# A change to a kernel

A Trainium2 kernel in Tile for eight cores. Each change is traced through the code before it is run; then its result is given, and at the end why.

## The inputs

From the reference program:

~~~python
D_MODEL = 1024
BATCH = 1
SEQ = 512
DEPTH = 2
CTX_LEN = 256
GRID_W = 64
N_BRANCH = 3
BRANCH_W = D_MODEL // 2
RET_HEADS = 4
RET_DK = BRANCH_W // RET_HEADS
DIFF_HEADS = 4
DIFF_DV = BRANCH_W // DIFF_HEADS
DIFF_DQK = DIFF_DV // 2
MLP_GROUPS = 4
MLP_GW = BRANCH_W // MLP_GROUPS
CHUNK = 128
RET_CHUNK = 128
Q_BLOCK = 128
ROPE_BASE = 10000.0
EPS = 1e-6
KV_SIZES = (BRANCH_W, BRANCH_W, BRANCH_W, BRANCH_W)
REST_SIZES = (BRANCH_W,) * 7 + (N_BRANCH * D_MODEL,)
IN_SIZES = KV_SIZES + REST_SIZES
KV_COLS = 4 * BRANCH_W
IN_COLS = KV_COLS + 7 * BRANCH_W + N_BRANCH * D_MODEL
kernel_name = "hybrid_retention_gmlp_diffattn_prefix_dit"
_drawn_inputs = setup_float32
def setup_float32(seed: int = 0) -> dict:
    key = jax.random.key(0)
    ks = jax.random.split(key, 16)
    f32 = jnp.float32
    nrm = jax.random.normal
    x = nrm(ks[0], (BATCH, SEQ, D_MODEL), f32)
    c = nrm(ks[1], (BATCH, D_MODEL), f32)
    ctx = nrm(ks[2], (BATCH, CTX_LEN, D_MODEL), f32)
    c_ctx = nrm(ks[3], (D_MODEL,), f32)
    w_mod = nrm(ks[4], (DEPTH, D_MODEL, 3 * D_MODEL), f32) * (0.5 * D_MODEL ** -0.5)
    b_mod = 0.02 * nrm(ks[5], (DEPTH, 3 * D_MODEL), f32)
    g_pre = 1.0 + 0.05 * nrm(ks[6], (DEPTH, D_MODEL), f32)
    g_post = 1.0 + 0.05 * nrm(ks[7], (DEPTH, D_MODEL), f32)
    w_in = nrm(ks[8], (DEPTH, D_MODEL, IN_COLS), f32) * (D_MODEL ** -0.5)
    base = jnp.log(2.0 ** (5.0 + jnp.arange(RET_HEADS, dtype=f32)) - 1.0)
    ret_decay_logit = base[None, None, :] + 0.1 * nrm(ks[9], (DEPTH, 2, RET_HEADS), f32)
    mlp_w_s = nrm(ks[10], (DEPTH, MLP_GROUPS, CHUNK, CHUNK), f32) * (CHUNK ** -0.5)
    mlp_b_s = 1.0 + 0.1 * nrm(ks[11], (DEPTH, MLP_GROUPS, CHUNK), f32)
    diff_lambda_q = 0.1 * nrm(ks[12], (DEPTH, 2, DIFF_DQK), f32)
    diff_lambda_k = 0.1 * nrm(ks[13], (DEPTH, 2, DIFF_DQK), f32)
    w_branch_out = nrm(ks[14], (DEPTH, N_BRANCH, BRANCH_W, D_MODEL), f32) * (BRANCH_W ** -0.5)
    w_out = nrm(ks[15], (DEPTH, D_MODEL, D_MODEL), f32) * (D_MODEL ** -0.5)
    return {"x": x, "c": c, "ctx": ctx, "c_ctx": c_ctx, "w_mod": w_mod, "b_mod": b_mod,
            "g_pre": g_pre, "g_post": g_post, "w_in": w_in, "ret_decay_logit": ret_decay_logit,
            "mlp_w_s": mlp_w_s, "mlp_b_s": mlp_b_s, "diff_lambda_q": diff_lambda_q,
            "diff_lambda_k": diff_lambda_k, "w_branch_out": w_branch_out, "w_out": w_out}
def setup_float32(seed=0):
    import zlib
    import numpy as np
    out = dict(_drawn_inputs(seed))
    spreads = {}
    factors = {'g_post': 2.762, 'diff_lambda_q': 2.672, 'diff_lambda_k': 8.0}
    for name, (base, spread) in spreads.items():
        noise = np.random.default_rng([zlib.crc32(name.encode()), seed]).standard_normal(out[name].shape)
        drawn = base * np.exp(spread * noise) if base else spread * noise
        out[name] = __import__('jax').numpy.asarray(drawn.astype(out[name].dtype))
    for name, factor in factors.items():
        out[name] = (out[name] * factor).astype(out[name].dtype)
    return out
def setup_inputs():
    return {k: jnp.asarray(v).astype(jnp.bfloat16) for k, v in setup_float32(0).items()}
~~~

## The kernel

This version passes the check below. Parts that the changes do not touch are left out, as marked.

~~~python
import math
import numpy as np
import ml_dtypes
import concourse.bass as bass
from concourse import mybir
from concourse.kernels.custom_comms.operand import get_peer_info
from concourse.libnrt import ArmIdentity
from concourse.replica_groups import logical_to_physical_core_id
BF = mybir.dt.bfloat16
F32 = mybir.dt.float32
ACT = mybir.ActivationFunctionType
OP = mybir.AluOpType
AX = mybir.AxisListType
# ... lines 14 to 33 left out
    rope = np.zeros((2, 128, 4, 384), np.float32)
    rope[:, :, 0, 256:] = 1.0
    rope[:, :, 2, 256:] = 1.0
    sv = np.zeros((2, 128, 8), np.float32)
# ... lines 38 to 43 left out
        sv[s] = np.array([s, 1 - s, 256 + 128 * s, 512 - 128 * s, 128 + 384 * s, 640 - 384 * s, 0, 0])
# ... lines 45 to 49 left out
    diff = (np.arange(256)[None, :] - i[:, None]).astype(np.float32)
    bf = ml_dtypes.bfloat16
    return rope.reshape(2, 128, -1).astype(bf), sv, mats.astype(bf), diff
def kernel(tc, ins, outs):
    nc = tc.nc
    rope_np, sv_np, mats_np, diff_np = _tables()
    rope_d = nc.inline_tensor(rope_np, name="rope_tab")
    sv_d = nc.inline_tensor(sv_np, name="s_tab")
    mats_d = nc.inline_tensor(mats_np, name="mat_tab")
    diff_d = nc.inline_tensor(diff_np, name="diff_tab")
    V, S, G, T = nc.vector, nc.scalar, nc.gpsimd, nc.tensor
# ... lines 61 to 69 left out
    ):
# ... lines 71 to 80 left out
        with tc.manual_schedule(engines={mybir.EngineType.PE, mybir.EngineType.DVE, mybir.EngineType.Activation, mybir.EngineType.Pool, mybir.EngineType.SP}), tc.collective(replica_groups=GROUPS, shared_outs=shared, sems=13) as cc:
            (sem_mod0, sem_mod1, sem_kv0, sem_kv1, sem_st0, sem_st1,
# ... lines 83 to 90 left out
            def group_send(src_of, dst_of, sem):
                for arm, lg, pa in arms():
                    near, far, fmask = [], [], 0
                    for qd in range(4):
                        p = pa(2 * qd + (lg & 1))
                        info = get_peer_info(arm.pa, p)
                        piece = ([src_of(qd)], [bass.Dst(dst_of(lg >> 1), rid=p.rid, pnc=p.pnc, write_sem=sem.sem)])
# ... lines 98 to 120 left out
            def final_fill():
                for arm, lg, pa in arms():
                    if lg:
                        p = pa(lg)
                        for sem in (sem_f0, sem_f1):
                            for _ in range(4):
                                cc.remote_sem_update(sem, pid=p.pnc, routing_id=p.rid, dma_engine_mask=0xFFFF)
            wm = {}
            def load_wm(l):
                wm[l] = wp.tile([128, 8, 384], BF, name="wm", tag="wm")
# ... lines 131 to 171 stand in the diff
                                      reason="few loads in flight")
                chain.append(ins_)
# ... lines 174 to 181 stand in the diff
                wv[l] = wp.tile([128, 8, 2, 128], BF, name="w_v", tag="w_v", bufs=1)
                load_blk(wv[l][:, :, 0, :], l, "rv")
                load_blk(wv[l][:, :, 1, :], l, "dv")
# ... lines 185 to 190 stand in the diff
                for b in ("mu", "mg"):
                    wqk[l][b] = wp.tile([128, 8, 128], BF, name=f"w_{b}", tag=f"w_{b}", bufs=1)
# ... lines 193 to 198 left out
            def load_out(l):
                wbo[l], wou[l] = [], []
                for b in range(3):
                    t = wp.tile([128, 4, 1024], BF, name=f"w_bo{b}", tag=f"w_bo{b}", bufs=1)
                    for h in range(2):
                        throttled(nc.sync.dma_start(
                            out=t[:, 2 * h:2 * h + 2, :],
                            in_=ins["w_branch_out"][l, b].rearrange("(k p) c -> p k c", p=128)[:, 2 * h:2 * h + 2, :]))
                    wbo[l].append(t)
                t = wp.tile([128, 8, 1024], BF, name="w_out", tag="w_out", bufs=1)
                for h in range(4):
                    throttled(nc.sync.dma_start(
# ... lines 211 to 222 stand in the diff
            V.memset(warm[:], 0.0)
            lns = cp.tile([128, 1], F32, name="lns")
            LNS = math.log(128.0 ** -0.5)
            SCL = 128.0 ** -0.5
# ... lines 227 to 231 left out
            def keep_warm(n):
                pw = pp.tile([128, 256], F32, name="pj", tag="pj")
                for _ in range(n):
                    T.matmul(pw[:], lhsT=warm[:, 0:128], rhs=warm[:], start=True, stop=True)
# ... lines 236 to 240 left out
            V.tensor_tensor(labs[:], lab[:], lgx[:], OP.max)
# ... lines 242 to 254 stand in the diff
            V.tensor_scalar(csb[:], cs[:], 0.5, None, OP.mult)
            psc_ = pp.tile([128, 64], BF, name="pj", tag="pj")
            T.transpose(psc_[:, 0:16], csb[:], ident[0:16, 0:16])
            scT = cp.tile([128, 16], BF, name="scT")
# ... lines 259 to 261 left out
            psg_ = pp.tile([128, 64], BF, name="pj", tag="pj")
            T.transpose(psg_[:, 0:38], grow[0:38, :], ident[0:38, 0:38])
            gT = cp.tile([128, 38], F32, name="gT")
            V.tensor_copy(gT[:], psg_[:, 0:38])
            gsx, ggp = {}, {}
            def modulation(l, sem):
                ml = cp.tile([128, 6], F32, name=f"modloc{l}")
                psm = [pp.tile([128, 2], F32, name="pj", tag="pj") for j in range(3)]
                for k in range(8):
# ... lines 271 to 277 stand in the diff
                mv = modall[l][:].rearrange("p r (j v) -> p (r j) v", v=2)
                g = cp.tile([128, 2, 8], F32, name=f"gsx{l}")
# ... lines 280 to 283 left out
            def post_gain(l, mv):
                gg = cp.tile([128, 2, 8], F32, name=f"ggc{l}")
# ... lines 286 to 311 stand in the diff
                sc = cp.tile([128, 16], F32, name=f"msc{l}")
                def col(i):
                    return sc[:, i:i + 1]
# ... lines 315 to 328 left out
                yield
                for jt in range(2):
                    w1 = tp.tile([128, 256], F32, name="mw", tag="mw")
# ... lines 332 to 348 stand in the diff
            rs0 = cp.tile([128, 4], F32, name="rs0")
            for t in (0, 1, 2):
                jk = ap.tile([128, 1024], F32, name="z", tag="z") if t == 1 else ap.tile([128, 1024], BF, name="junk", tag="xnf")
                if t == 1:
                    V.scalar_tensor_tensor(jk[:], xt[:, t, :], 1.0, xt[:, t, :], OP.mult, OP.mult, accum_out=ss0[:, t:t + 1])
                else:
                    S.activation(jk[:], xt[:, t, :], ACT.Square, accum_out=ss0[:, t:t + 1])
            for t in range(3):
                V.tensor_scalar(rs0[:, t:t + 1], ss0[:, t:t + 1], 1.0 / 1024, EPS, OP.mult, OP.add)
# ... lines 358 to 381 stand in the diff
                dprod = tp.tile([128, 256], F32, name="mw", tag="mw")
                G.tensor_tensor(dprod[:], dlam[:, 0, :], dlam[:, 1, :], OP.mult)
                dsum = cp.tile([128, 4], F32, name="dsum")
                V.tensor_reduce(dsum[:], dprod[:].rearrange("p (a b) -> p a b", b=64), AX.X, OP.add)
                dexp = cp.tile([128, 4], F32, name="dexp")
                S.activation(dexp[:], dsum[:], ACT.Exp)
                for l in range(2):
                    V.scalar_tensor_tensor(lam[:, l:l + 1], dexp[:, 2 * l:2 * l + 1], lam_init[l], dexp[:, 2 * l + 1:2 * l + 2], OP.add, OP.subtract)
                yield
            wsT = cp.tile([128, 2, 128], BF, name="wsT")
            def spatial():
                psw = pp.tile([128, 2, 128], BF, name="pj", tag="pj")
                for l in range(2):
# ... lines 395 to 401 stand in the diff
                    while tasks and len(active) < window:
                        active.append(tasks.pop(0))
                    for g in list(active):
                        try:
# ... lines 406 to 418 stand in the diff
                nt = ntile[l]
                kvo = ap.tile([128, 1536], BF, name=f"kvo{l}", tag="kvo")
                rqT = ap.tile([128, 384], BF, name=f"rqT{l}", tag="rqT")
                dqT = ap.tile([128, 384], BF, name=f"dqT{l}", tag="dqT")
                sg = ap.tile([128, 3, 256], BF, name=f"sg{l}", tag="sg")
                mvb = ap.tile([128, 3, 128], BF, name=f"mvb{l}", tag="mvb")
                st = ap.tile([128, nt, 6], F32, name=f"st{l}")
                osend = ap.tile([128, 4, 3, ntok[l]], BF, name=f"osend{l}", tag="osend")
                gsend = ap.tile([128, 4, 6, ntok[l]], BF, name=f"gsend{l}", tag="gsend")
                def proj(ps_, wk, ctx, k0=0, k1=8):
                    n = 384 if ctx else 256
                    for k in range(k0, k1):
                        T.matmul(ps_[:, 0:n], lhsT=wk(k), rhs=h[:, k, 0:n], start=(k == 0), stop=(k == 7))
# ... lines 432 to 446 stand in the diff
                def values(t):
                    ps_ = pp.tile([128, 256], F32, name="pj", tag="pj")
# ... lines 449 to 471 stand in the diff
                    yield
                def spread(fn, src, dst, br):
                    fn(dst[:, :, br, 0:64], src[:, 0:256].rearrange("p (a b) -> p a b", a=4), 0)
                    if full:
                        fn(dst[:, :, br, 64:96], src[:, 256:384].rearrange("p (a b) -> p a b", a=4), 1)
                ug = ap.tile([128, 384], BF, name=f"ug{l}", tag="ug")
                ub = ap.tile([128, 384], BF, name=f"ub{l}", tag="ub")
# ... lines 479 to 494 stand in the diff
                    j = kt % 3
                    rsrc[kt] = (buf[:, j * 128:(j + 1) * 128], buf[:, 768 + 256 * j:896 + 256 * j],
                                buf[:, 384 + j * 128:512 + j * 128], buf[:, 896 + 256 * j:1024 + 256 * j])
                ret_c1, ret_c2 = 1.0 / (128 * 0.25), EPS / 0.25
                on = ap.tile([128, 2, 3, 128], BF, name=f"on{l}", tag="on")
                rss = ap.tile([128, 12], F32, name=f"rss{l}", tag="rss")
                A = ap.tile([128, 6, 256], BF, name=f"A{l}", tag="A")
                Ac = ap.tile([128, 2, 128], BF, name="Ac") if full else None
                def ret_own():
# ... lines 504 to 532 stand in the diff
                    V.tensor_scalar(rss[:, 3 + t:4 + t], rss[:, t:t + 1], ret_c1, ret_c2, OP.mult, OP.add)
                    rsqrt(rss[:, 6 + t:7 + t], rss[:, 3 + t:4 + t], 1)
                    yield
                    V.scalar_tensor_tensor(on[:, 0, t, :], ps_[:], rss[:, 6 + t:7 + t], sg[:, t, 0:128], OP.mult, OP.mult)
# ... lines 537 to 539 left out
                def diff(t):
                    nk = 384 if t < 2 else 128
# ... lines 542 to 558 stand in the diff
                    V.tensor_tensor(pm[0][:, :, 0:nk], pm[0][:, :, 0:nk], pm[1][:, :, 0:nk], OP.subtract)
                    V.tensor_scalar(c(6), c(2), c(2), dc2, OP.mult, OP.mult)
                    yield
                    pst = pp.tile([128, 6, 128], BF, name="pj", tag="pj")
                    kts = list(range(6)) if t < 2 else [2, 5]
# ... lines 564 to 575 stand in the diff
                    V.tensor_scalar(c(8), c(7), dc1, c(6), OP.mult, OP.add)
# ... lines 577 to 581 left out
                def mix():
# ... lines 583 to 589 left out
                    yield
                    pss = pp.tile([128, 384], F32, name="pj", tag="pj")
                    for t in range(nt):
                        T.matmul(pss[:, t * 128:(t + 1) * 128], lhsT=vn[:, t, :], rhs=wsT[:, l, :], start=True, stop=True)
                    yield
                    spb = tp.tile([128, 384], BF, name="spb", tag="spb", bufs=1)
                    V.tensor_tensor(spb[:, 0:nq].rearrange("p (t i) -> p t i", i=128), pss[:, 0:nq].rearrange("p (t i) -> p t i", i=128),
                                    bs[:, l, :].unsqueeze(1).to_broadcast([128, nt, 128]), OP.add)
                    spread(lambda d, s_, i: V.scalar_tensor_tensor(
                        d, s_, 0.5, ug[:, 256 * i:256 * i + (128 if i else 256)].rearrange("p (a b) -> p a b", a=4), OP.mult, OP.mult),
                        spb, osend, 1)
# ... lines 601 to 614 stand in the diff
                        for t in range(nt):
                            T.transpose(pst[:, t * 128:(t + 1) * 128], on[:, i, t, :], ident)
                        if i:
# ... lines 618 to 637 stand in the diff
                n = ntok[l]
                yT = ap.tile([128, 2, 4, n], BF, name=f"yT{l}", tag="yT")
                P = ap.tile([128, 8, 384], BF, name=f"P{l}", tag="hT")[:].rearrange("p k t -> p (k t)")[:, 0:24 * n].rearrange("p (a b t) -> p a b t", a=4, b=6)
# ... lines 641 to 645 left out
                                two = pp.tile([128, 2, 512], F32, name="sc", tag="sc", bufs=2)
                            ps_ = two[:, b % 2, 0:4 * n].rearrange("p (c t) -> p c t", c=4)
                        else:
                            ps_ = pp.tile([128, 4, n], F32, name="pj", tag="pj")[:]
# ... lines 650 to 659 left out
                for hf in (0, 1):
                    pv = P[:, 2 * hf:2 * hf + 2].rearrange("p a b t -> p (a b t)")
                    V.tensor_tensor(pv, pv, grecv[l][:, 2 * hf:2 * hf + 2].rearrange("p a b t -> p (a b t)"), OP.mult)
                    pb = P[:, 2 * hf:2 * hf + 2].rearrange("p a (b h) t -> p a b (h t)", h=2)
# ... lines 664 to 679 stand in the diff
                for h in range(2):
# ... lines 681 to 692 stand in the diff
            for h in merge(0, xres, x1):
                if xn1 is None:
# ... lines 695 to 702 left out
            psh = pp.tile([128, 8, 96], BF, name="pj", tag="pj")
# ... lines 704 to 707 left out
            for v, (a, b) in enumerate(((0, 64), (64, 96))):
                V.tensor_tensor(hm[:, :, a:b], psh[:, :, a:b], gsx[1][:, v, :].unsqueeze(2).to_broadcast([128, 8, b - a]), OP.mult)
# ... lines 710 to 727 stand in the diff
                final_send(h, xf[:, h * 512:(h + 1) * 512], (sem_f0, sem_f1)[h])
# ... lines 729 to 734 left out
~~~

## The check

Each version is built for the chip and then run in the instruction-level simulator with its race detector on. The run must end, and the outputs must be finite and agree with the reference within bounds. A version can fail by a data race, a semaphore race, a deadlock, NaN or inf, wrong values, a read of memory that it has not written, or a refusal by the build. The simulator fills memory that was never written with NaN and refuses most reads of bytes that still belong to an earlier tile. Tile gives a tile its slot at its first write; tiles of one tag take their slots in the order in which the code first writes them, while other ready work may be reordered; a deadlock over slots is found when the kernel is built.

## Change 1, to the kernel above

~~~diff
--- before.py
+++ after.py
@@ -131,41 +131,51 @@
                 for h in range(2):
                     nc.sync.dma_start(out=wm[l][:, 4 * h:4 * h + 4, :],
                                       in_=ins["w_mod"][l].rearrange("(k p) c -> p k c", p=128)[:, 4 * h:4 * h + 4, :])
+            sync = nc.sync.dma_start
+            crow = cp.tile([16, 128], BF, name="crow")
+            sync(out=crow[0:8, :], in_=ins["c"][0].rearrange("(k p) -> k p", p=128))
+            sync(out=crow[8:16, :], in_=ins["c_ctx"].rearrange("(k p) -> k p", p=128))
             load_wm(0)
             rdl = cp.tile([128, 4], BF, name="rdl")
             S.dma_start(out=rdl[:], in_=ins["ret_decay_logit"].rearrange("l t h -> (l t h)").partition_broadcast(128))
-            crow = cp.tile([16, 128], BF, name="crow")
-            S.dma_start(out=crow[0:8, :], in_=ins["c"][0].rearrange("(k p) -> k p", p=128))
-            S.dma_start(out=crow[8:16, :], in_=ins["c_ctx"].rearrange("(k p) -> k p", p=128))
             mats = cp.tile([128, 3, 128], BF, name="mats")
             S.dma_start(out=mats[:], in_=mats_d[:, :, :])
             ident = mats[:, 0, :]
+            grow = cp.tile([64, 128], BF, name="grow")
+            S.dma_start(out=grow[32:38, :], in_=ins["b_mod"].rearrange("l (k p) -> (l k) p", p=128))
+            sync(out=grow[0:16, :], in_=ins["g_pre"].rearrange("l (k p) -> (l k) p", p=128))
+            sync(out=grow[16:32, :], in_=ins["g_post"].rearrange("l (k p) -> (l k) p", p=128))
             xt = ap.tile([128, 3, 1024], BF, name="xt", tag="xt")
-            nc.sync.dma_start(out=xt[:, 0:2, :], in_=ins["x"][0].rearrange("(t p) d -> p t d", p=128))
-            nc.sync.dma_start(out=xt[:, 2, :], in_=ins["ctx"][0])
-            grow = cp.tile([64, 128], BF, name="grow")
-            S.dma_start(out=grow[0:16, :], in_=ins["g_pre"].rearrange("l (k p) -> (l k) p", p=128))
-            S.dma_start(out=grow[16:32, :], in_=ins["g_post"].rearrange("l (k p) -> (l k) p", p=128))
-            S.dma_start(out=grow[32:38, :], in_=ins["b_mod"].rearrange("l (k p) -> (l k) p", p=128))
+            for t in range(2):
+                sync(out=xt[:, t, :], in_=ins["x"][0, 128 * t:128 * t + 128, :])
+            sync(out=xt[:, 2, :], in_=ins["ctx"][0])
+            dif = cp.tile([128, 256], F32, name="dif")
+            sync(out=dif[:], in_=diff_d[:, :])
             sv = cp.tile([128, 8], F32, name="sv")
-            nc.sync.dma_start(out=sv[:], in_=sv_d[bass.ds(s, 1), :, :].rearrange("a p n -> p (a n)"))
-            dif = cp.tile([128, 256], F32, name="dif")
-            S.dma_start(out=dif[:], in_=diff_d[:, :])
+            sync(out=sv[:], in_=sv_d[bass.ds(s, 1), :, :].rearrange("a p n -> p (a n)"))
             rope = cp.tile([128, 4, 384], BF, name="rope")
             dlam = cp.tile([128, 2, 256], BF, name="dlam")
             wsr = cp.tile([128, 2, 128], BF, name="wsr")
             bs = cp.tile([128, 2, 128], BF, name="bs")
             def load_rest():
-                nc.sync.dma_start(out=rope[:], in_=rope_d[bass.ds(s, 1), :, :].rearrange("a p (n t) -> p (a n) t", t=384))
-                S.dma_start(out=dlam[:, 0, :], in_=ins["diff_lambda_q"].rearrange("l t h -> (l t h)").partition_broadcast(128))
-                S.dma_start(out=dlam[:, 1, :], in_=ins["diff_lambda_k"].rearrange("l t h -> (l t h)").partition_broadcast(128))
-                S.dma_start(out=wsr[:], in_=ins["mlp_w_s"].rearrange("l g i j -> i (l g) j"))
-                S.dma_start(out=bs[:], in_=ins["mlp_b_s"].rearrange("l g i -> (l g i)").partition_broadcast(128).rearrange("p (l i) -> p l i", l=2))
+                throttled(sync(out=rope[:], in_=rope_d[bass.ds(s, 1), :, :].rearrange("a p (n t) -> p (a n) t", t=384)))
+            def load_small():
+                sync(out=dlam[:, 0, :], in_=ins["diff_lambda_q"].rearrange("l t h -> (l t h)").partition_broadcast(128))
+                sync(out=dlam[:, 1, :], in_=ins["diff_lambda_k"].rearrange("l t h -> (l t h)").partition_broadcast(128))
+                sync(out=wsr[:], in_=ins["mlp_w_s"].rearrange("l g i j -> i (l g) j"))
+                sync(out=bs[:], in_=ins["mlp_b_s"].rearrange("l g i -> (l g i)").partition_broadcast(128).rearrange("p (l i) -> p l i", l=2))
             BLK = {"rk": 0, "rv": 1, "dk": 2, "dv": 3, "rq": 4, "rg": 5, "dq": 6, "dg": 7, "mu": 8, "mv": 9, "mg": 10}
             wqk = [{} for _ in range(2)]
             wv, wg, wl, wbo, wou = {}, {}, {}, {}, {}
             chain = []
+            def after(ins_, other):
+                tc.add_manual_dep(ins_.ins, other.ins.name,
+                                  mybir.DependencyInfo(mybir.DependencyClass.Sync, mybir.DependencyReason.DATA),
+                                  reason="send first")
+            hold = []
             def throttled(ins_):
+                while hold:
+                    after(ins_, hold.pop())
                 if len(chain) >= 3:
                     tc.add_manual_dep(ins_.ins, chain[-3].ins.name,
                                       mybir.DependencyInfo(mybir.DependencyClass.Sync, mybir.DependencyReason.DATA),
@@ -174,8 +184,10 @@
             def load_blk(dst, l, b):
                 throttled(nc.sync.dma_start(
                     out=dst, in_=ins["w_in"][l].rearrange("(k p) c -> p k c", p=128)[:, :, bass.ds(q * 128 + BLK[b] * 512, 128)]))
-            def load_in(l, then=lambda: None):
+            def load_in(l, then=lambda: None, then2=lambda: None):
                 for b in ("rk", "dk"):
+                    if b == "dk":
+                        yield
                     wqk[l][b] = wp.tile([128, 8, 128], BF, name=f"w_{b}", tag=f"w_{b}", bufs=1)
                     load_blk(wqk[l][b][:], l, b)
                 then()
@@ -185,6 +197,7 @@
                 for b in ("rq", "dq"):
                     wqk[l][b] = wp.tile([128, 8, 128], BF, name=f"w_{b}", tag=f"w_{b}", bufs=1)
                     load_blk(wqk[l][b][:], l, b)
+                then2()
                 wg[l] = wp.tile([128, 8, 3, 128], BF, name="w_g", tag="w_g", bufs=1)
                 for i, b in enumerate(("rg", "dg", "mv")):
                     load_blk(wg[l][:, :, i, :], l, b)
@@ -211,12 +224,9 @@
                         out=t[:, 2 * h:2 * h + 2, :],
                         in_=ins["w_out"][l].rearrange("(k p) c -> p k c", p=128)[:, 2 * h:2 * h + 2, :]))
                 wou[l] = t
-            load_in(0, load_rest)
-            xres = ap.tile([96, 1024], BF, name="xres")
-            nc.sync.dma_start(out=xres[0:64], in_=ins["x"][0, bass.ds(q * 64, 64), :])
-            nc.sync.dma_start(out=xres[64:96], in_=ins["ctx"][0, bass.ds(q * 32, 32), :])
-            load_wm(1)
-            load_out(0)
+            early = load_in(0, load_rest, load_small)
+            next(early)
+            dm = cp.tile([128, 4], F32, name="dm")
             mhalf = cp.tile([128, 4], F32, name="mhalf")
             V.memset(mhalf[:], -0.5)
             warm = cp.tile([128, 256], BF, name="warm")
@@ -242,13 +252,13 @@
             lm = cp.tile([128, 4], F32, name="lm")
             V.tensor_scalar(lm[:], lab[:], 0.0, None, OP.max)
             le = cp.tile([128, 4], F32, name="le")
+            S.activation(dm[:], mhalf[:], ACT.Exp)
             S.activation(le[:], labs[:], ACT.Exp, scale=-1.0)
             ct = cp.tile([16, 128], F32, name="ct")
             S.activation(ct[:], crow[:], ACT.Tanh, scale=0.5)
             ll = cp.tile([128, 4], F32, name="ll")
             S.activation(ll[:], le[:], ACT.Ln, bias=1.0)
-            dexp0 = cp.tile([128, 4], F32, name="dexp0")
-            S.activation(dexp0[:], le[:], ACT.Exp)
+            S.activation(dm[:], le[:], ACT.Exp)
             cs = cp.tile([16, 128], F32, name="cs")
             V.scalar_tensor_tensor(cs[:], ct[:], 1.0, crow[:], OP.add, OP.mult)
             csb = cp.tile([16, 128], BF, name="csb")
@@ -271,7 +281,9 @@
                     for j in range(3):
                         T.matmul(psm[j][:], lhsT=wm[l][:, k, j * 128:(j + 1) * 128], rhs=scT[:, k::8], start=(k == 0), stop=(k == 7))
                 for j in range(3):
-                    V.tensor_scalar(ml[:, 2 * j:2 * j + 2], psm[j][:], gT[:, 32 + 3 * l + j:33 + 3 * l + j], None, OP.add)
+                    last = V.tensor_scalar(ml[:, 2 * j:2 * j + 2], psm[j][:], gT[:, 32 + 3 * l + j:33 + 3 * l + j], None, OP.add)
+                if l == 0:
+                    hold.append(last)
                 inc = cc.remote_dma_broadcast_einops(modall[l][:], ml[:], remote_sem=sem, repeat="R p f -> S p R f")
                 cc.wait_inc(sem, inc, acquire=[modall[l][:]])
             def gains(l):
@@ -286,26 +298,36 @@
                 for v in range(2):
                     V.tensor_tensor(gg[:, v, :], mv[:, 16:24, v], gT[:, 16 + l * 8:24 + l * 8], OP.mult)
                 ge = tp.tile([128, 8, 96], BF, name="gexp", tag="gexp", bufs=1)
-                G.tensor_copy(ge[:, :, 0:64], gg[:, 0, :].unsqueeze(2).to_broadcast([128, 8, 64]))
-                G.tensor_copy(ge[:, :, 64:96], gg[:, 1, :].unsqueeze(2).to_broadcast([128, 8, 32]))
+                V.tensor_copy(ge[:, :, 0:64], gg[:, 0, :].unsqueeze(2).to_broadcast([128, 8, 64]))
+                V.tensor_copy(ge[:, :, 64:96], gg[:, 1, :].unsqueeze(2).to_broadcast([128, 8, 32]))
+                yield
                 r = ap.tile([96, 1024], BF, name=f"ggp{l}")
+                ggp[l] = r
                 for h in range(2):
                     psr = pp.tile([96, 512], F32, name="pj", tag="pj")
                     for k4 in range(4):
                         T.matmul(psr[:, k4 * 128:(k4 + 1) * 128], lhsT=ge[:, h * 4 + k4, :], rhs=ident, start=True, stop=True)
+                    yield
                     S.copy(r[:, h * 512:(h + 1) * 512], psr[:])
-                ggp[l] = r
-            keep_warm(4)
+            keep_warm(18)
             modulation(0, sem_mod0)
+            for _ in early:
+                pass
+            xres = ap.tile([96, 1024], BF, name="xres")
+            load_wm(1)
+            load_out(0)
+            sync(out=xres[0:64], in_=ins["x"][0, bass.ds(q * 64, 64), :])
+            sync(out=xres[64:96], in_=ins["ctx"][0, bass.ds(q * 32, 32), :])
             idsc = cp.tile([128, 128], BF, name="idsc")
-            G.tensor_scalar(idsc[:], ident, SCL, None, OP.mult)
             rpos = cp.tile([128, 2, 256], F32, name="rpos")
             rneg = cp.tile([128, 2, 256], F32, name="rneg")
-            for jt in range(2):
-                G.tensor_scalar(rpos[:, jt, :], dif[:], -128.0 * jt, 0.0, OP.add, OP.max)
-                G.tensor_tensor(rneg[:, jt, :], rpos[:, jt, :], dif[:], OP.subtract)
-                if jt:
-                    G.tensor_scalar(rneg[:, jt, :], rneg[:, jt, :], 128.0, None, OP.add)
+            def distances():
+                V.tensor_scalar(idsc[:], ident, SCL, None, OP.mult)
+                for jt in range(2):
+                    V.tensor_scalar(rpos[:, jt, :], dif[:], -128.0 * jt, 0.0, OP.add, OP.max)
+                for jt in range(2):
+                    V.tensor_tensor(rneg[:, jt, :], rpos[:, jt, :], dif[:], OP.subtract)
+                V.tensor_scalar(rneg[:, 1, :], rneg[:, 1, :], 128.0, None, OP.add)
             Mx, Mc = {}, {}
             def masks(l):
                 f, b = lg[:, 2 * l:2 * l + 1], lg[:, 2 * l + 1:2 * l + 2]
@@ -332,17 +354,19 @@
                     V.tensor_scalar(w1[:], rneg[:, jt, :], b, None, OP.mult)
                     V.scalar_tensor_tensor(w1[:], rpos[:, jt, :], f, w1[:], OP.mult, OP.add)
                     S.activation(M[:, jt, :], w1[:], ACT.Exp, bias=lns[:])
-                    G.tensor_tensor(M[:, jt, jt * 128:(jt + 1) * 128], M[:, jt, jt * 128:(jt + 1) * 128], idsc[:], OP.add)
+                    yield
+                    V.tensor_tensor(M[:, jt, jt * 128:(jt + 1) * 128], M[:, jt, jt * 128:(jt + 1) * 128], idsc[:], OP.add)
                     yield
                 for kt, o in ((2, 8), (5, 10)):
                     e2 = tp.tile([128, 256], BF, name="mw2", tag="mw2")
                     S.activation(M[:, kt, :], dif[:], ACT.Exp, scale=f, bias=col(o))
                     S.activation(e2[:], dif[:], ACT.Exp, scale=col(4), bias=col(o + 1))
-                    G.tensor_tensor(M[:, kt, :], M[:, kt, :], e2[:], OP.add)
+                    yield
+                    V.tensor_tensor(M[:, kt, :], M[:, kt, :], e2[:], OP.add)
                     yield
                 if l == 0:
                     mc = ap.tile([128, 2, 128], BF, name="Mc")
-                    G.tensor_copy(mc[:, 0, :], M[:, 0, 0:128])
+                    V.tensor_copy(mc[:, 0, :], M[:, 0, 0:128])
                     S.activation(mc[:, 1, :], dif[:, 0:128], ACT.Exp, scale=col(2), bias=col(6))
                     Mc[0] = mc
             ss0 = cp.tile([128, 4], F32, name="ss0")
@@ -358,24 +382,22 @@
                 rsqrt(rs0[:, t:t + 1], rs0[:, t:t + 1], 1)
             for t in range(3):
                 V.tensor_scalar(xt[:, t, :], xt[:, t, :], rs0[:, t:t + 1], None, OP.mult)
+            distances()
             mk0 = masks(0)
             next(mk0)
             keep_warm(16)
             hT = ap.tile([128, 8, 384], BF, name="hT", tag="hT")
-            psx = []
-            for k2 in range(4):
-                pst = pp.tile([128, 2, 384], BF, name="pj", tag="pj")
-                for i in range(2):
-                    for t in range(3):
-                        T.transpose(pst[:, i, t * 128:(t + 1) * 128], xt[:, t, (2 * k2 + i) * 128:(2 * k2 + i + 1) * 128], ident)
-                psx.append(pst)
-            pw = pp.tile([128, 2, 512], F32, name="sc", tag="sc", bufs=2)
-            for _ in range(12):
-                T.matmul(pw[:, 0, 0:256], lhsT=warm[:, 0:128], rhs=warm[:], start=True, stop=True)
+            psx = [pp.tile([128, 4, 256], BF, name="pj", tag="pj") for _ in range(2)]
+            psc_ = pp.tile([128, 8, 128], BF, name="pj", tag="pj")
+            for k in range(8):
+                for t in range(3):
+                    T.transpose(psx[k // 4][:, k % 4, t * 128:(t + 1) * 128] if t < 2 else psc_[:, k, :],
+                                xt[:, t, k * 128:(k + 1) * 128], ident)
+            keep_warm(6)
             mv0 = gains(0)
             for k in range(8):
-                V.tensor_scalar(hT[:, k, 0:256], psx[k // 2][:, k % 2, 0:256], gsx[0][:, 0, k:k + 1], mv0[:, k, 0:1], OP.mult, OP.add)
-                S.activation(hT[:, k, 256:384], psx[k // 2][:, k % 2, 256:384], ACT.Identity, scale=gsx[0][:, 1, k:k + 1], bias=mv0[:, k, 1:2])
+                V.tensor_scalar(hT[:, k, 0:256], psx[k // 4][:, k % 4, :], gsx[0][:, 0, k:k + 1], mv0[:, k, 0:1], OP.mult, OP.add)
+                S.activation(hT[:, k, 256:384], psc_[:, k, :], ACT.Identity, scale=gsx[0][:, 1, k:k + 1], bias=mv0[:, k, 1:2])
             lam_init = [0.8 - 0.6 * math.exp(-0.3 * l) for l in range(2)]
             lam = cp.tile([128, 2], F32, name="lam")
             def lambdas():
@@ -395,7 +417,7 @@
                     T.transpose(psw[:, l, :], wsr[:, l, :], ident)
                 yield
                 V.tensor_copy(wsT[:], psw[:])
-            def run(tasks, window=2, fill=None):
+            def pipe(tasks, window=2, fill=None):
                 tasks = list(tasks)
                 active = []
                 while tasks or active:
@@ -406,13 +428,12 @@
                             next(g)
                         except StopIteration:
                             active.remove(g)
-                    if fill:
-                        for f in fill:
-                            try:
-                                next(f)
-                                break
-                            except StopIteration:
-                                pass
+                    if fill is not None:
+                        next(fill, None)
+                    yield
+            def run(tasks, window=2, fill=None):
+                for _ in pipe(tasks, window, fill):
+                    pass
             def layer(l, h, side):
                 full = l == 0
                 nq = 384 if full else 256
@@ -432,15 +453,17 @@
                 def roped(blk, dst, n, which, scale):
                     ps_ = pp.tile([128, 384], F32, name="pj", tag="pj")
                     proj(ps_, lambda k: wqk[l][blk][:, k, :], n == 384)
+                    yield
                     zc = tp.tile([128, 256], BF, name="zc", tag="zc")
                     S.activation(zc[:], ps_[:, 0:256], ACT.Copy, scale=scale)
                     t1 = tp.tile([128, 256], BF, name="t1", tag="t1")
-                    G.tensor_tensor(t1[:], zc[:], rope[:, 2 * which, 0:256], OP.mult)
+                    V.tensor_tensor(t1[:], zc[:], rope[:, 2 * which, 0:256], OP.mult)
                     if n == 384:
                         S.activation(dst[:, 256:384], ps_[:, 256:384], ACT.Copy, scale=scale)
                     yield
                     p2 = pp.tile([128, 256], F32, name="pj", tag="pj")
                     T.matmul(p2[:], lhsT=mats[:, 1 + which, :], rhs=zc[:], start=True, stop=True)
+                    yield
                     t2 = tp.tile([128, 256], BF, name="t2", tag="t2")
                     V.tensor_tensor(t2[:], p2[:], rope[:, 2 * which + 1, 0:256], OP.mult)
                     V.tensor_tensor(dst[:, 0:256], t1[:], t2[:], OP.add)
@@ -449,23 +472,23 @@
                     for k in range(8):
                         T.matmul(ps_[:], lhsT=h[:, k, t * 128:(t + 1) * 128], rhs=wv[l][:, k, :, :].rearrange("p a b -> p (a b)"),
                                  start=(k == 0), stop=(k == 7))
-                    V.tensor_copy(kvo[:, 768 + 256 * t:1024 + 256 * t], ps_[:])
-                    yield
+                    yield
+                    S.copy(kvo[:, 768 + 256 * t:1024 + 256 * t], ps_[:])
                 def send_kv():
                     pair_send(kvo[:], peer[l][:], (sem_kv0, sem_kv1)[l])
                     cc.wait_inc((sem_kv0, sem_kv1)[l], 16, acquire=[peer[l][:]])
-                    yield
                 def gate(t):
                     ps_ = pp.tile([128, 384], F32, name="pj", tag="pj")
                     for k in range(8):
                         T.matmul(ps_[:], lhsT=h[:, k, t * 128:(t + 1) * 128], rhs=wg[l][:, k, :, :].rearrange("p a b -> p (a b)"),
                                  start=(k == 0), stop=(k == 7))
+                    yield
                     th = tp.tile([128, 256], F32, name="th", tag="th", bufs=1)
                     S.activation(th[:], ps_[:, 0:256], ACT.Tanh, scale=0.5)
+                    S.copy(mvb[:, t, :], ps_[:, 256:384])
+                    yield
                     V.bn_stats(st[:, t, :], ps_[:, 256:384])
-                    S.copy(mvb[:, t, :], ps_[:, 256:384])
                     V.scalar_tensor_tensor(sg[:, t, :], th[:], 1.0, ps_[:, 0:256], OP.add, OP.mult)
-                    yield
                 def send_stats():
                     group_send(lambda qd: st[:], lambda qs: strecv[l][:, qs], (sem_st0, sem_st1)[l])
                     cc.wait_inc((sem_st0, sem_st1)[l], 32, acquire=[strecv[l][:]])
@@ -479,16 +502,17 @@
                 def mlp_u():
                     psu = pp.tile([128, 384], F32, name="pj", tag="pj")
                     proj(psu, lambda k: wqk[l]["mu"][:, k, :], full)
+                    yield
                     S.copy(ub[:, 0:nq], psu[:, 0:nq])
-                    yield
                 def mlp_g():
                     psg = pp.tile([128, 384], F32, name="pj", tag="pj")
                     proj(psg, lambda k: wqk[l]["mg"][:, k, :], full)
+                    yield
                     th = tp.tile([128, 384], F32, name="th4", tag="th4")
                     S.activation(th[:, 0:nq], psg[:, 0:nq], ACT.Tanh, scale=0.5)
+                    yield
                     V.scalar_tensor_tensor(ug[:, 0:nq], th[:, 0:nq], 1.0, psg[:, 0:nq], OP.add, OP.mult)
                     G.tensor_tensor(ug[:, 0:nq], ug[:, 0:nq], ub[:, 0:nq], OP.mult)
-                    yield
                 rsrc = {}
                 for kt in range(6):
                     buf = kvo if kt < 3 else peer[l]
@@ -504,29 +528,31 @@
                     for kt in (0, 1, 2):
                         ps_ = pp.tile([128, 256], F32, name="pj", tag="pj")
                         T.matmul(ps_[:], lhsT=rsrc[kt][0], rhs=rqT[:, 0:256], start=True, stop=True)
+                        yield
                         V.tensor_tensor(A[:, kt, :], ps_[:], Mx[l][:, kt, :], OP.mult)
-                        yield
                 def ret_peer():
                     ps_ = pp.tile([128, 2, 256], F32, name="pj", tag="pj")
                     for i, kt in enumerate((3, 4)):
                         T.matmul(ps_[:, i, :], lhsT=rsrc[kt][0], rhs=rqT[:, 0:256], start=True, stop=True)
+                    yield
                     V.tensor_tensor(A[:, 3:5, :], ps_[:], Mx[l][:, 3:5, :], OP.mult)
-                    yield
                     ps_ = pp.tile([128, 256], F32, name="pj", tag="pj")
                     T.matmul(ps_[:], lhsT=rsrc[5][0], rhs=rqT[:, 0:256], start=True, stop=True)
+                    yield
                     V.tensor_tensor(A[:, 5, :], ps_[:], Mx[l][:, 5, :], OP.mult)
                     if full:
                         ps_ = pp.tile([128, 2, 128], F32, name="pj", tag="pj")
                         for i, kt in enumerate((2, 5)):
                             T.matmul(ps_[:, i, :], lhsT=rsrc[kt][0], rhs=rqT[:, 256:384], start=True, stop=True)
+                        yield
                         V.tensor_tensor(Ac[:], ps_[:], Mc[0][:], OP.mult)
-                    yield
                 def ret_out(t):
                     ps_ = pp.tile([128, 128], F32, name="pj", tag="pj")
                     kts = range(6) if t < 2 else (2, 5)
                     for n, kt in enumerate(kts):
                         lh = A[:, kt, t * 128:(t + 1) * 128] if t < 2 else Ac[:, n, :]
                         T.matmul(ps_[:], lhsT=lh, rhs=rsrc[kt][1], start=(n == 0), stop=(n == len(kts) - 1))
+                    yield
                     jk = tp.tile([128, 128], BF, name="jk", tag="jk")
                     S.activation(jk[:], ps_[:], ACT.Square, accum_out=rss[:, t:t + 1])
                     yield
@@ -542,17 +568,20 @@
                     ko = 384 - nk
                     def c(i):
                         return dss[:, t, i:i + 1]
-                    pm = []
+                    pm, pcs = [], []
                     for m in range(2):
                         psc = pp.tile([128, 2, 512], F32, name="sc", tag="sc", bufs=2)
                         for hb, buf in enumerate((kvo, peer[l])):
                             T.matmul(psc[:, hb, 0:nk], lhsT=dqT[64 * m:64 * m + 64, t * 128:(t + 1) * 128],
                                      rhs=buf[64 * m:64 * m + 64, 384 + ko:768], start=True, stop=True)
-                        V.tensor_reduce(c(m), psc[:, :, 0:nk], AX.XY, OP.max, negate=True)
+                        pcs.append(psc)
+                    yield
+                    for m in range(2):
+                        V.tensor_reduce(c(m), pcs[m][:, :, 0:nk], AX.XY, OP.max, negate=True)
                         p = tp.tile([128, 2, 384], BF, name=f"p{m}", tag=f"p{m}")
-                        S.activation(p[:, :, 0:nk], psc[:, :, 0:nk], ACT.Exp, bias=c(m), accum_out=c(2 + m))
+                        S.activation(p[:, :, 0:nk], pcs[m][:, :, 0:nk], ACT.Exp, bias=c(m), accum_out=c(2 + m))
                         pm.append(p)
-                        yield
+                    yield
                     V.reciprocal(c(4), c(3))
                     V.tensor_scalar(c(5), c(2), lam[:, l:l + 1], c(4), OP.mult, OP.mult)
                     V.tensor_scalar(pm[1][:, :, 0:nk], pm[1][:, :, 0:nk], c(5), None, OP.mult)
@@ -564,12 +593,14 @@
                     for n, kt in enumerate(kts):
                         off = (kt % 3) * 128 if t < 2 else 0
                         T.transpose(pst[:, n, :], pm[0][:, kt // 3, off:off + 128], ident)
+                    yield
                     aT = tp.tile([128, 6, 128], BF, name="aT", tag="aT")
                     S.copy(aT[:, 0:len(kts), :], pst[:, 0:len(kts), :])
                     yield
                     ps_ = pp.tile([128, 128], F32, name="pj", tag="pj")
                     for n, kt in enumerate(kts):
                         T.matmul(ps_[:], lhsT=aT[:, n, :], rhs=rsrc[kt][3], start=(n == 0), stop=(n == len(kts) - 1))
+                    yield
                     jk = tp.tile([128, 128], BF, name="jk", tag="jk")
                     S.activation(jk[:], ps_[:], ACT.Square, accum_out=c(7))
                     yield
@@ -601,14 +632,14 @@
                 def mlog(i):
                     ps_ = pp.tile([128, 384], F32, name="pj", tag="pj")
                     b, hh = i // 2, i % 2
-                    for k0 in (0, 4):
-                        proj(ps_, lambda k: wl[l, b][:, k, hh * 128:(hh + 1) * 128], full, k0, k0 + 4)
-                        if k0:
-                            th = tp.tile([128, 384], F32, name="th4", tag="th4")
-                            S.activation(th[:, 0:nq], ps_[:, 0:nq], ACT.Tanh, scale=0.5)
-                            eng = V if i == 5 else G
-                            spread(lambda d, s_, _: eng.tensor_scalar(d, s_, 1.0, None, OP.add), th, gsend, i)
-                        yield
+                    proj(ps_, lambda k: wl[l, b][:, k, hh * 128:(hh + 1) * 128], full, 0, 4)
+                    yield
+                    proj(ps_, lambda k: wl[l, b][:, k, hh * 128:(hh + 1) * 128], full, 4, 8)
+                    yield
+                    th = tp.tile([128, 384], F32, name="th4", tag="th4")
+                    S.activation(th[:, 0:nq], ps_[:, 0:nq], ACT.Tanh, scale=0.5)
+                    yield
+                    spread(lambda d, s_, _: V.tensor_scalar(d, s_, 1.0, None, OP.add), th, gsend, i)
                 def outs_t():
                     for br, i in ((0, 0), (2, 1)):
                         pst = pp.tile([128, 384], BF, name="pj", tag="pj")
@@ -618,20 +649,23 @@
                             spread(lambda d, s_, _: S.copy(d, s_), pst, osend, br)
                         else:
                             spread(lambda d, s_, _: V.tensor_copy(d, s_), pst, osend, br)
-                        yield
                     group_send(lambda qd: osend[:, qd], lambda qs: orecv[l][:, qs], (sem_o0, sem_o1)[l])
                     cc.wait_inc((sem_o0, sem_o1)[l], 32, acquire=[orecv[l][:]])
                 run([roped("rk", kvo[:, 0:384], 384, 0, 1.0), roped("dk", kvo[:, 384:768], 384, 1, 1.0),
-                     values(0), values(1), values(2)], fill=side[0])
-                run([send_kv()])
-                run([roped("rq", rqT, nq, 0, 1.0), roped("dq", dqT, nq, 1, 0.125)]
-                    + [gate(t) for t in range(nt)] + [send_stats()], fill=side[1])
-                run([mlp_u(), ret_own(), mlp_g()])
+                     values(0), values(1), values(2)], 3, fill=side[0])
+                send_kv()
+                for _ in side[0]:
+                    pass
+                run([roped("rq", rqT, nq, 0, 1.0), roped("dq", dqT, nq, 1, 0.125), gate(0), ret_own(), gate(1)], 3, fill=side[1])
                 ml = [mlog(i) for i in range(6)]
-                dts = [diff(0), ret_peer(), diff(1), ret_out(0), mix()] + ([diff(2)] if full else []) + [ret_out(t) for t in range(1, nt)]
-                run(dts, 3, fill=ml[0:3])
-                run([outs_t()])
-                run(ml)
+                bts = ([gate(2)] if full else []) + [send_stats()] + side[2] + [mlp_u(), mlp_g()] + ml[:3]
+                fill = pipe(bts, 2)
+                dts = [diff(0), ret_peer(), ret_out(0), diff(1), mix()] + ([diff(2)] if full else []) + [ret_out(t) for t in range(1, nt)]
+                run(dts, 3, fill=fill)
+                tail = pipe([fill] + ml[3:], 2)
+                next(tail)
+                outs_t()
+                run([tail])
                 group_send(lambda qd: gsend[:, qd], lambda qs: grecv[l][:, qs], (sem_g0, sem_g1)[l])
                 cc.wait_inc((sem_g0, sem_g1)[l], 32, acquire=[grecv[l][:]])
             def merge(l, res, dst):
@@ -664,16 +698,16 @@
                     V.tensor_tensor(pb[:, :, 0, :], pb[:, :, 0, :], pb[:, :, 1, :], OP.add)
                     V.tensor_tensor(yT[:, hf].rearrange("p (a b) t -> p a (b t)", a=2), pb[:, :, 0, :], pb[:, :, 2, :], OP.add)
                 keep_warm(8)
-                pso = pp.tile([128, 2, 512], F32, name="sc", tag="sc", bufs=2)
                 sm = ap.tile([128, 8], F32, name=f"sm{l}")
                 z = ap.tile([128, 1024], F32, name="z", tag="z")
                 jk = ap.tile([128, 1024], BF, name="junk", tag="xnf")
                 for h in range(2):
+                    pso = pp.tile([128, 512], F32, name="pj", tag="pj")
                     for k in range(8):
-                        T.matmul(pso[0:n, h, :], lhsT=yT[:, k // 4, k % 4, :], rhs=wou[l][:, k, h * 512:(h + 1) * 512],
+                        T.matmul(pso[0:n, :], lhsT=yT[:, k // 4, k % 4, :], rhs=wou[l][:, k, h * 512:(h + 1) * 512],
                                  start=(k == 0), stop=(k == 7))
-                    S.activation(jk[0:n, h * 512:(h + 1) * 512], pso[0:n, h, :], ACT.Square, accum_out=sm[0:n, h:h + 1])
-                    V.tensor_tensor(z[0:n, h * 512:(h + 1) * 512], pso[0:n, h, :], ggp[l][0:n, h * 512:(h + 1) * 512], OP.mult)
+                    S.activation(jk[0:n, h * 512:(h + 1) * 512], pso[0:n, :], ACT.Square, accum_out=sm[0:n, h:h + 1])
+                    V.tensor_tensor(z[0:n, h * 512:(h + 1) * 512], pso[0:n, :], ggp[l][0:n, h * 512:(h + 1) * 512], OP.mult)
                 V.tensor_tensor(sm[0:n, 2:3], sm[0:n, 0:1], sm[0:n, 1:2], OP.add)
                 V.tensor_scalar(sm[0:n, 3:4], sm[0:n, 2:3], 1.0 / 1024, 4 * EPS, OP.mult, OP.add)
                 rsqrt(sm[0:n, 4:5], sm[0:n, 3:4], 1)
@@ -681,12 +715,12 @@
                     cols = slice(h * 512, (h + 1) * 512)
                     V.scalar_tensor_tensor(dst[0:n, cols], z[0:n, cols], sm[0:n, 4:5], res[0:n, cols], OP.mult, OP.add)
                     yield h
-            for _ in mk0:
+            def mod1():
+                modulation(1, sem_mod1)
+                yield
+            layer(0, hT, (pipe([mk0], 1), pipe([spatial(), lambdas()], 1), [mod1(), post_gain(0, mv0)]))
+            for _ in load_in(1):
                 pass
-            layer(0, hT, ([lambdas()], [spatial()]))
-            modulation(1, sem_mod1)
-            post_gain(0, mv0)
-            load_in(1)
             x1 = ap.tile([96, 1024], F32, name="x1")
             sn = ap.tile([128, 8], F32, name="sn")
             xn1 = None
@@ -710,18 +744,19 @@
                 V.tensor_tensor(hs[:, :, a:b], hm[:, :, a:b], mv1[:, 0:8, v].unsqueeze(2).to_broadcast([128, 8, b - a]), OP.add)
             group_send(lambda qd: hs[:], lambda qs: hall[:, qs], sem_h)
             cc.wait_inc(sem_h, 32, acquire=[hall[:]])
-            final_fill()
-            for _ in masks(1):
-                pass
-            post_gain(1, mv1)
-            keep_warm(20)
+            mk1 = masks(1)
+            next(mk1)
+            keep_warm(24)
+            def fills():
+                final_fill()
+                yield
             hT1 = ap.tile([128, 8, 384], BF, name="hT1", tag="xt")
             for k2 in range(4):
                 V.tensor_copy(hT1[:, 2 * k2:2 * k2 + 2, 0:256].rearrange("p k (q t) -> p k q t", t=64),
                               hall[:, :, 2 * k2:2 * k2 + 2, 0:64].rearrange("p q k t -> p k q t"))
                 S.copy(hT1[:, 2 * k2:2 * k2 + 2, 256:384].rearrange("p k (q t) -> p k q t", t=32),
                        hall[:, :, 2 * k2:2 * k2 + 2, 64:96].rearrange("p q k t -> p k q t"))
-            layer(1, hT1, ([], []))
+            layer(1, hT1, (pipe([mk1], 1), None, [fills(), post_gain(1, mv1)]))
             load_out(1)
             xf = ap.tile([64, 1024], BF, name="xf", tag="xf")
             for h in merge(1, x1, xf):
~~~

### Trace

**Step 1. Hunks in order.**
- Loads: `crow`, `grow`, `dif` and `sv` move between the SP and ACT queues. `load_rest` is split, adding `load_small`. `after`, `hold` and `throttled` are new or changed. `load_in` becomes a generator.
- `dm` replaces `dexp0`. `modulation` appends to `hold` for l == 0.
- `post_gain` becomes a generator. Masks and distances move from Pool to DVE.
- The prologue transposes use two `psx` tiles and one `psc_` tile, tag "pj".
- `run` is rebuilt on `pipe`, with `fill` now a generator.
- `roped`, `values`, `gate`, `mlp_*`, `ret_*`, `diff` and `mlog` yield between the PSUM write and its read.
- `dts` is reordered. `bts` takes `gate(2)`, `send_stats`, `mod1` and more as fill.
- `merge` puts `pso` in "pj". The layer calls pass three-part sides.

**Step 2. Loads and `hold`.** Does the held DMA wait on something that needs it? `next(early)` issues only the "rk" load and stops at `if b == "dk": yield`. `modulation(0, sem_mod0)` then appends `last`, a DVE add that needs `wm[0]`, `scT` and `gT`. Their loads stand earlier in SP and ACT order. The first throttled load after it is "dk", and the `while hold` loop empties the list onto that one load. No cycle forms. `dm` is written by ACT from `mhalf`, which `V.memset(mhalf[:], -0.5)` has filled.

**Step 3. Prologue PSUM.** A `psx` tile holds 4·256·2 = 2048 bytes, and `psc_` holds 8·128·2 = 2048 bytes. Each fills exactly one bank. "sc" takes two buffers of 2·512·4 = 4096 bytes, which is four banks. The Trainium skill's PSUM page gives 8 banks of 2 KiB per partition, so "pj" has at most four slots. Two `psx`, one `psc_` and one `keep_warm(6)` tile make four. DVE reads the `psx` banks and ACT reads `psc_`, so the two readers use different banks. This part stands.

**Step 4. K/V phase of layer 0.** The window is 3, and each task holds at most one "pj" tile. `pipe([mk0], 1)` advances the masks, whose printed part uses no PSUM. The loop `for _ in side[0]: pass` then finishes them before `ret_own` reads `Mx[l]`. `send_kv()` no longer contains a yield and is called directly, so it does run.

**Step 5. Query phase.** Is `rqT` written before `ret_own` reads it? Rounds 1 to 3 run rq, dq and `gate(0)`, and `gate(0)` ends in round 3. In round 4 the active list is rq, dq, `ret_own`. The rq task writes `dst[:, 0:256]` earlier in that same round, so the order holds. Round 1 has three projections plus `psw`, which is four "pj" tiles. That just fits.

**Step 6. Diff phase, layer 0, round by round.** `dts` starts with `diff(0), ret_peer(), ret_out(0)`, all admitted in round 1. `bts` starts with `gate(2), send_stats(), mod1()` under window 2.
- Round 1: `diff(0)` takes two "sc" tiles. `ret_peer` writes "pj" tile a. `ret_out(0)` writes tile b. `gate(2)` writes tile c. `send_stats` runs its send.
- Round 2: `ret_peer` reads a and writes d. `ret_out(0)` does Square on b and will read it again. `gate(2)` does Tanh on c. `send_stats` ends.
- Round 3: `ret_peer` reads d and, since `full` is true, writes e. `ret_out(0)` computes `rss` and yields, still holding b. `gate(2)` reads c for the last time and ends. `mod1` is admitted and calls `modulation(1, sem_mod1)`.

**Step 7. Does `modulation` find three slots in round 3?** Tiles b and e are live, and `psm` asks for three: 2 + 3 = 5 against at most four slots. The first writes come in the order `for k in range(8)` then `for j in range(3)`. At k = 0, `psm[0]` and `psm[1]` take the two free slots, and `psm[2]` must wait for b or e.

The last read of b is `V.scalar_tensor_tensor(on[:, 0, t, :], ps_[:], ...)` in round 4. The last read of e is `V.tensor_tensor(Ac[:], ps_[:], Mc[0][:], OP.mult)`, also in round 4. Both are DVE instructions.

Before both of them in DVE code order stands `last = V.tensor_scalar(ml[:, 2 * j:2 * j + 2], psm[j][:], ...)`. Its j = 0 instance needs the k = 7 matmul of `psm[0]`. On PE that matmul stands behind the blocked k = 0 matmul of `psm[2]`.

PE therefore waits for a slot that only later DVE work can free, while DVE waits for PE. `tc.manual_schedule(engines={... PE, ... DVE, ...})` names both engines, which points to code order on each. The Trainium skill also says the VectorE queue is strict FIFO and that MATMULs start and complete in program order. With code order kept, the cycle closes.

**Step 8. Could the cycle open?** Only if DVE's round 4 reads were placed ahead of the `psm` adds, which would mean reordering a manually scheduled engine. The lines that set up the pools are left out, but the bank sum bounds "pj" at four whatever they say.

**Step 9. Remaining places: data order.** Does `ret_out(0)` read a complete `A`? In round 1 it multiplies `A[:, kt, ...]` for `range(6)`. `ret_peer` writes `A[:, 3:5, :]` only in round 2 and `A[:, 5, :]` in round 3. In layer 0 the slices 3 to 5 have not been written when they are read, and no dependency can be drawn from writes traced later.

A second case is like it. `send_stats` sends `st[:]` in round 1, while `V.bn_stats(st[:, t, :], ...)` for t = 2 comes in round 3. Both would bring reads of never-written bytes into the run if it started.

**Step 10. Rest, briefly.** `outs_t` has no yield left and is called directly. For `pso`, `merge` takes one "pj" tile per half and reads it in the same pass. In layer 1 `nt` is 2, so `gate(2)` is absent and `send_stats` follows both gates, but the `ret_out(0)` order fault repeats.

**Step 11. Weighing.** Three faults are found. The slot cycle through `mod1` is met first, since a deadlock over slots is found at the build. It rests on PE and DVE keeping code order, as the manual schedule suggests. If the build got past it, the unwritten `A` slices and `st[:, 2, :]` would be read, with G or E as the likely result. The forecast is a deadlock over the "pj" slots in layer 0.

Verdict before the run: it deadlocks (chance of passing: 4 in 100).

### Result

The version deadlocked.

~~~text
concourse.bass_interp.DeadlockException: Deadlock detected!
Tile pj_919 (needed by I-922, InstMatmult from kernel.py::282) is waiting for a slot of tag 'pj' (without tag= or offset=, a tile's tag is its name) of pool 'ps' (bufs=4); all of that tag's slots are held by pj_743, pj_909, pj_917, pj_918.
Tile w_mu_1483 (needed by I-1484, InstDMACopy from kernel.py::185) is waiting for a slot of tag 'w_mu' (without tag= or offset=, a tile's tag is its name) of pool 'wpool' (bufs=1); all of that tag's slots are held by w_mu_266.
If the tiles on a line above must be live at the same time, raise bufs= for their tag or give some of them another tag.
Core 0, ins I-923, InstMatmult from kernel.py::282 deadlocked waiting for instruction I-922, InstMatmult from kernel.py::282 to start in instruction I-923
Core 0, ins I-924, InstMatmult from kernel.py::282 deadlocked waiting for instruction I-923, InstMatmult from kernel.py::282 to start in instruction I-924
Core 0, ins I-928, InstMatmult from kernel.py::282 deadlocked waiting for instruction I-927, InstMatmult from kernels/tile_own_8
~~~

## Trying a fix

Step 7 found it: pj_919 is the third psm tile, waiting at I-922, with pj_917 and pj_918 the first two, and pj_743 and pj_909 its b and e. w_mu_1483 only follows. Step 9's two order faults, and mix reading ug before mlp_g, are mended too.

~~~diff
--- before.py
+++ after.py
@@ -277,10 +277,10 @@
             def modulation(l, sem):
                 ml = cp.tile([128, 6], F32, name=f"modloc{l}")
-                psm = [pp.tile([128, 2], F32, name="pj", tag="pj") for j in range(3)]
-                for k in range(8):
-                    for j in range(3):
-                        T.matmul(psm[j][:], lhsT=wm[l][:, k, j * 128:(j + 1) * 128], rhs=scT[:, k::8], start=(k == 0), stop=(k == 7))
+                psm = pp.tile([128, 3, 2], F32, name="pj", tag="pj")
                 for j in range(3):
-                    last = V.tensor_scalar(ml[:, 2 * j:2 * j + 2], psm[j][:], gT[:, 32 + 3 * l + j:33 + 3 * l + j], None, OP.add)
+                    for k in range(8):
+                        T.matmul(psm[:, j, :], lhsT=wm[l][:, k, j * 128:(j + 1) * 128], rhs=scT[:, k::8], start=(k == 0), stop=(k == 7))
+                for j in range(3):
+                    last = V.tensor_scalar(ml[:, 2 * j:2 * j + 2], psm[:, j, :], gT[:, 32 + 3 * l + j:33 + 3 * l + j], None, OP.add)
                 if l == 0:
                     hold.append(last)
@@ -659,7 +659,7 @@
                 run([roped("rq", rqT, nq, 0, 1.0), roped("dq", dqT, nq, 1, 0.125), gate(0), ret_own(), gate(1)], 3, fill=side[1])
                 ml = [mlog(i) for i in range(6)]
-                bts = ([gate(2)] if full else []) + [send_stats()] + side[2] + [mlp_u(), mlp_g()] + ml[:3]
+                bts = [pipe(([gate(2)] if full else []) + [send_stats()], 1)] + side[2] + ml[:3]
                 fill = pipe(bts, 2)
-                dts = [diff(0), ret_peer(), ret_out(0), diff(1), mix()] + ([diff(2)] if full else []) + [ret_out(t) for t in range(1, nt)]
+                dts = [diff(0), ret_peer(), mlp_u(), mlp_g(), ret_out(0), diff(1), mix()] + ([diff(2)] if full else []) + [ret_out(t) for t in range(1, nt)]
                 run(dts, 3, fill=fill)
                 tail = pipe([fill] + ml[3:], 2)
~~~

modulation now holds one slot, its three groups run one after another in one bank, and round 1 of layer 0 needs exactly four. send_stats follows gate(2); ret_out(0) starts in round 5, or 4 in layer 1, after A is full; ug is written before mix. Layer 1 asks for a fifth slot in round 4, which the next ACT copy frees. Left-out lines and cross-core order remain the risk, so a pass is likely, not certain. Chance of passing: 70 in 100.

The patched version passed the check.

The pass confirms the slot cure for the check; the patched version was not run on a chip. No run tested a hunk alone, so the reordered tasks are not proven. That `mix` read `ug` too early is only likely: it rests on the number of yields in left-out lines. Given up: in both layers `modulation` no longer starts all three column groups on the first half of `wm`, before the second half lands.

## Why change 1 failed

The deciding rule is that, where a manual schedule keeps the engines' code order, a tile's first write must find a slot that is free or whose holder's last access, read or write, can run before it in that order. The four slots come from the pool's `bufs=4`, the most that the bank sum allows, and the kept order from `manual_schedule`, which names PE and DVE. In the kernel before, `modulation(1, sem_mod1)` ran only after `layer(0, ...)` had finished, so no tile of that layer was live when it asked for three.

On a chip. The build stops while the instructions are being ordered, so no program exists and nothing reaches a chip.

The trace in hindsight. Steps 6 and 7 decided it, and their count holds against the code and the message. The result also settles step 8's doubt about code order. One detail of step 1 is false: `sv` does not change queue, since `nc.sync.dma_start(out=sv[:], ...)` and `sync(out=sv[:], ...)` are both on SP. Nothing later rests on it. Step 8's "Only if" is too narrow: the cycle would also open if PE ran all of `psm[0]`'s matmuls before the first of `psm[2]`, since the j = 0 add would then free a slot. The manual schedule keeps PE's order too, so the forecast stands.

Step 9's two faults, the unwritten `A` slices and the early send of `st[:]`, follow from the code, but the build stopped first, so neither was seen in a run. The patched version has neither: `ret_out(0)` is admitted only after `ret_peer` has filled `A`, and the inner `pipe(..., 1)` finishes `gate(2)` before `send_stats` begins.

The trace did not ask when `mix` reads `ug`. In the failing version `mlp_g` would write it as a fill task in round 9 of layer 0. `mix` would be admitted in round 5 if the left-out end of `ret_out` has no yield, and would likely read it sooner. In the patched version `mlp_g` ends in round 5, before `mix` is admitted.

To carry over. When a helper that takes one or more tiles of a tag is moved into a fill between generators that now yield before the last read of their own tiles, count every live tile of that tag at the round it starts. Then check whether the reads that free them are coded later on an engine that the helper must also pass.
